# A change to a kernel

A Trainium2 kernel in raw Bass. Each change is traced through the code before it is run; then its result is given, and at the end why.

## The inputs

From the reference program:

~~~python
D_MODEL = 1024
BATCH = 1
SEQ = 512
DEPTH = 1
CHUNK = 64
HEAD_DIM = 64
SB_HEADS = 8
FOX_HEADS = 8
SB_WIDTH = SB_HEADS * HEAD_DIM
FOX_WIDTH = FOX_HEADS * HEAD_DIM
MIX_WIDTH = SB_WIDTH + FOX_WIDTH
FFN_HIDDEN = 2816
Q_BLOCK = 128
N_SUBLAYERS = 3
EPS = 1e-6
IN_COLS = 3 * SB_WIDTH + 4 * FOX_WIDTH + FOX_HEADS
kernel_name = 'hybrid_stickbreak_forgetting_macaron_block'
_drawn_inputs = setup_inputs
def setup_inputs(seed: int = 0) -> dict:
    key = jax.random.key(seed)
    ks = jax.random.split(key, 24)
    f32 = jnp.float32
    def nrm(k, shape, s):
        return jax.random.normal(k, shape, f32) * s
    def gain(k, shape):
        return 1.0 + 0.05 * jax.random.normal(k, shape, f32)
    d = D_MODEL
    return {
        'x': jax.random.normal(ks[0], (BATCH, SEQ, d), f32),
        'c': jax.random.normal(ks[1], (BATCH, d), f32),
        'w_ada': nrm(ks[2], (DEPTH, d, 3 * N_SUBLAYERS * d), 0.5 * d ** -0.5),
        'b_ada': nrm(ks[3], (DEPTH, 3 * N_SUBLAYERS * d), 0.02),
        'g_ffn1': gain(ks[4], (DEPTH, d)),
        'w_ffn1_up': nrm(ks[5], (DEPTH, d, 2 * FFN_HIDDEN), d ** -0.5),
        'w_ffn1_down': nrm(ks[6], (DEPTH, FFN_HIDDEN, d), FFN_HIDDEN ** -0.5),
        'g_mix': gain(ks[7], (DEPTH, d)),
        'w_in': nrm(ks[8], (DEPTH, d, IN_COLS), d ** -0.5),
        'b_forget': 2.0 + 0.5 * jax.random.normal(ks[9], (DEPTH, FOX_HEADS), f32),
        'g_fox_q': gain(ks[10], (DEPTH, HEAD_DIM)),
        'g_fox_k': gain(ks[11], (DEPTH, HEAD_DIM)),
        'g_sb_out': gain(ks[12], (DEPTH, SB_WIDTH)),
        'g_fox_out': gain(ks[13], (DEPTH, FOX_WIDTH)),
        'w_out': nrm(ks[14], (DEPTH, MIX_WIDTH, d), MIX_WIDTH ** -0.5),
        'g_ffn2': gain(ks[15], (DEPTH, d)),
        'w_ffn2_up': nrm(ks[16], (DEPTH, d, 2 * FFN_HIDDEN), d ** -0.5),
        'w_ffn2_down': nrm(ks[17], (DEPTH, FFN_HIDDEN, d), FFN_HIDDEN ** -0.5),
        'g_final': gain(ks[18], (d,)),
    }
def setup_inputs(seed=0):
    import zlib
    import numpy as np
    out = dict(_drawn_inputs(seed))
    spreads = {}
    factors = {'g_ffn1': 7.599,
     'g_mix': 3.992,
     'g_fox_q': 8.0,
     'g_fox_k': 8.0,
     'g_sb_out': 27.889,
     'g_fox_out': 42.478,
     'g_ffn2': 7.903}
    for name, (base, spread) in spreads.items():
        noise = np.random.default_rng([zlib.crc32(name.encode()), seed]).standard_normal(out[name].shape)
        drawn = base * np.exp(spread * noise) if base else spread * noise
        out[name] = __import__('jax').numpy.asarray(drawn.astype(out[name].dtype))
    for name, factor in factors.items():
        out[name] = (out[name] * factor).astype(out[name].dtype)
    return out
~~~

## The kernel

This version passes the check below. Parts that the changes do not touch are left out, as marked.

~~~python
from contextlib import ExitStack
import concourse.bass as bass
from concourse import mybir
ALU = mybir.AluOpType
ACT = mybir.ActivationFunctionType
F32 = mybir.dt.float32
F32R = mybir.dt.float32r
BF16 = mybir.dt.bfloat16
AX_X = mybir.AxisListType.X
EXP_LN_SET = "natural_log_exp_and_others"
P = 128
SEQ = 512
TB = SEQ // P
D = 1024
KC = D // P
FFN = 2816
FC = FFN // P
HD = 64
JOBS = 8
SBJ = 4
EPS = 1e-6
N_IDENT, N_CONSTS = 4, 15
NEG = -(2.0 ** 126)
WS = 1024
DOWN_PARTS = ((0, 8), (8, 8), (16, 6))
# ... lines 26 to 32 stand in the diff
T_DOWN1 = T_UP1 + 2 * FC
T_MIX = T_DOWN1 + 3 * KC
# ... lines 35 to 39 left out
RAW = 4
SPLIT = 2
# ... lines 42 to 105 left out
        c, part, half = queue[0]
# ... lines 107 to 153 left out
        before = units[p - 1] if p else None
# ... lines 155 to 214 left out
):
    ctx = ExitStack()
    with ctx:
        def sem(name):
            return ctx.enter_context(nc.semaphore(name))
# ... lines 220 to 226 left out
        def at(name, shape, dt, offset):
            return nc.alloc_sbuf_tensor_at(name, shape, dt, offset=slab_base + offset)
        def keep(name, shape, dt=F32):
            t = at(name, shape, dt, top[0])
            top[0] += size(shape, dt)
            return t
        slab_base = nc.sbuf_base - 207 * 1024
        xT = keep("xT", [P, KC, SEQ])
        w_raw = keep("w_raw", [P, RAW, WS])
        w_hi = keep("w_hi", [P, SPLIT, WS], F32R)
        w_lo = keep("w_lo", [P, SPLIT, WS], F32R)
        ident = keep("ident", [P, P])
        ident_bf = keep("ident_bf", [P, P], BF16)
# ... lines 240 to 242 left out
        ones = keep("ones", [P, 1])
        rowsel_f = keep("rowsel_f", [HD, JOBS])
        rowsel = keep("rowsel", [HD, JOBS], F32R)
        vcol = keep("vcol", [P, P])
# ... lines 247 to 253 stand in the diff
        small = keep("small", [P, 32])
        tmp_offset = top[0]
        tmp_a = keep("tmp_a", [P, 2, SEQ])
        tmp_b = keep("tmp_b", [P, 2, SEQ])
        tmp = at("tmp", [P, 4, SEQ], F32, tmp_offset)
        ssum = keep("ssum", [P, SEQ])
        rstd = keep("rstd", [P, SEQ])
        h_offset = top[0]
        h_hi = keep("h_hi", [P, KC, SEQ], F32R)
        h_lo = keep("h_lo", [P, KC, SEQ], F32R)
        region = top[0]
        hid_hi = at("hid_hi", [P, FC, SEQ], F32R, region)
# ... lines 266 to 279 stand in the diff
        v_hi = keep("v_hi", [P, 2, 2 * TB, 3, HD], F32R)
        v_lo = keep("v_lo", [P, 2, 2 * TB, 3, HD], F32R)
# ... lines 282 to 298 left out
        wf_lo = at("wf_lo", [P, KC * JOBS + P], F32R, beyond + 3 * SEQ * 4 + 1024)
        wf_raw = at("wf_raw", [P, KC, JOBS], F32, beyond + 3 * SEQ * 4 + 2048)
        assert top[0] <= 207 * 1024
# ... lines 302 to 318 stand in the diff
        w_hi_done, w_lo_done, w_used = sem("w_hi_done"), sem("w_lo_done"), sem("w_used")
        vec_turned, vec_cols = sem("vec_turned"), sem("vec_cols")
        cond_ready = sem("cond_ready")
# ... lines 322 to 328 stand in the diff
        mix_zero = sem("mix_zero")
        wf_split, wf_split_hi, f_logit, f_act, f_dve = (
            sem("wf_split"), sem("wf_split_hi"), sem("f_logit"), sem("f_act"), sem("f_dve"))
        chunk_hi, qk_ready, v_ready = (
            sem("chunk_hi"), sem("qk_ready"), sem("v_ready"))
        g_copy, g_exp, g_ln, g_ready = sem("g_copy"), sem("g_exp"), sem("g_ln"), sem("g_ready")
        s_done, relu_done, abs_done, eneg_done, e_ready, scan_done, d_ready, p_ready_sb = (
            sem("s_done"), sem("relu_done"), sem("abs_done"), sem("eneg_done"), sem("e_ready"),
# ... lines 337 to 350 left out
        up_v = [w.rearrange("o (k p) n -> (o p) k n", p=P) for w in (w_ffn1_up, w_ffn2_up)]
# ... lines 352 to 354 left out
        ada_v = w_ada.rearrange("o (k p) n -> (o p) k n", p=P)
        def col(row, n=1):
            return vcol[:, row:row + n]
        R_BADA, R_G = 0, (NADA, NADA + KC, NADA + 2 * KC)
        R_GO = NADA + 3 * KC
        R_C = R_GO + JOBS
        R_GQ, R_GK = R_C + KC, R_C + KC + 1
        def tile8(buf, slot, k=KC):
            return buf[:, slot, 0:WS].rearrange("p (k n) -> p k n", k=KC)[:, 0:k, :]
# ... lines 364 to 372 left out
            return [(0, slice(1, 5, 3), slice(0, 2)), (1, slice(1, 5, 3), slice(2, 4))]
# ... lines 374 to 380 stand in the diff
            what, n, _, _ = CHUNKS[ci]
# ... lines 382 to 401 left out
        block = ctx.enter_context(nc.Block())
# ... lines 403 to 443 left out
        def _(sp):
            def load_w(t, slot, dst, src):
                sp.wait_ge(w_lo_done, t - RAW + 1)
                sp.dma_start(dst, src).then_inc(w_in_sem[slot], 16)
            def load_up(ffn, base, f, j):
                for half in range(2):
# ... lines 450 to 484 stand in the diff
                for j in range(4):
# ... lines 486 to 491 left out
            for kind, n, _, tile in CHUNKS:
                if kind == "v":
                    c0 = (2 if n < 2 else 5) * 512 + (n % 2) * 256
# ... lines 495 to 497 left out
                else:
                    c0 = (3 * 512 if n >= SBJ else 0) + (n % SBJ) * P + {"q": 0, "k": 512, "g": 3 * 512}[kind]
# ... lines 500 to 520 left out
        def _(pe):
            mm = nc.tensor.matmul
            def three(dst, wh, wl, xh, xl, start, stop, skip=False):
                mm(dst, wh, xh, start=start, stop=False, skip_group_check=skip)
                mm(dst, wh, xl, start=False, stop=False, skip_group_check=skip)
                return mm(dst, wl, xh, start=False, stop=stop, skip_group_check=skip)
            def split_ready(t):
# ... lines 528 to 578 stand in the diff
                    split_ready(base + n)
                return three(bank[2 * (n % 2) + n // 2][:], tile8(hi, n % 2)[:, k, :], tile8(lo, n % 2)[:, k, :],
                             h_hi[:, k, :], h_lo[:, k, :], k == 0, k == KC - 1)
            def first_tiles(base, k, hi2, lo2):
                for n in range(4):
                    last = tile_chunk(base, n, k, hi2, lo2)
# ... lines 585 to 635 stand in the diff
                    n = 4 * i + j
                    pe.wait_ge(x_upd, n + KC - 1)
                    for part, (k0, nk) in enumerate(DOWN_PARTS):
                        t = T_DOWN1 + 3 * j + part
                        split_ready(12 * i + t)
                        if part == 2:
                            pe.wait_ge(hid_done, FC)
                        for k in range(nk):
                            last = three(bank[j % 2][:], tile8(w_hi, t % 2)[:, k, :], tile8(w_lo, t % 2)[:, k, :],
                                         hid_hi[:, k0 + k, :], hid_lo[:, k0 + k, :],
# ... lines 646 to 654 stand in the diff
                             h_hi[:, k, :], h_lo[:, k, :],
# ... lines 656 to 659 left out
            for step in STEPS:
# ... lines 661 to 722 left out
                elif kind == "turn":
# ... lines 724 to 730 left out
                        pe.wait_ge(pt_ready, unit - 1)
# ... lines 732 to 738 stand in the diff
                    last.then_inc(t_done, 1)
# ... lines 740 to 823 left out
        def _(act):
            a = nc.scalar.activation
            def split_hi(t, slot=None, raw=None, used=None):
# ... lines 827 to 836 left out
                else:
                    act.wait_ge(w_used, t - SPLIT + 1)
                a(w_hi[:, s, :], w_raw[:, r, :], ACT.Copy).then_inc(w_hi_done, 1)
            nc.scalar.preload_act_table_set(EXP_LN_SET)
            act.wait_ge(vec_zero, 1)
            for src, row, rows in ((c, R_C, KC), (b_ada, R_BADA, NADA), (g_ffn1, R_G[0], KC), (g_mix, R_G[1], KC),
                                   (g_ffn2, R_G[2], KC), (g_sb_out, R_GO, SBJ), (g_fox_out, R_GO + SBJ, SBJ)):
                act.dma_start(vecs[row:row + rows, :], src.rearrange("o (r p) -> (o r) p", p=P)).then_inc(vec_in, 16)
# ... lines 845 to 865 stand in the diff
                act.wait_ge(xn_done, n + 1)
                a(h_hi[:, k, :], tmp[:, k % 4, :], ACT.Identity,
                  bias=ada[:, 3 * KC * s + k:3 * KC * s + k + 1]).then_inc(h_hi_done, 1)
# ... lines 869 to 872 left out
                        split_first(T_UP2 + 3, w3_hi)
# ... lines 874 to 910 stand in the diff
                    split_hi(t + SPLIT, half, (2 * j + half + SPLIT) % RAW)
                    if half == 0:
                        a(tmp_a[:, j, :], bank[j][:], ACT.Silu).then_inc(silu_done, 1)
                hidden_high(f, j, hid0)
            def hidden_high(f, j, hid0):
# ... lines 916 to 929 stand in the diff
            with act.Fori(1, FC // 2) as i:
# ... lines 931 to 933 left out
            with act.Fori(0, 2) as i:
                for j in range(4):
                    for part in range(3):
                        t = T_DOWN1 + 3 * j + part
# ... lines 938 to 944 stand in the diff
            f_z, f_e = ssum[0:JOBS, :], nrm[0:JOBS, :]
# ... lines 946 to 1075 left out
            for n in range(KC):
                if n < 2:
                    split_hi(n + T_OUT + 4, used=n + T_OUT)
# ... lines 1079 to 1085 stand in the diff
            make_rstd(2)
            for h in range(2):
                act.wait_ge(row_done, h + 1)
                a(gate_row[:, 0, h * 512:(h + 1) * 512], bank[6 + h][:], ACT.Copy).then_inc(row_copied, 1)
# ... lines 1090 to 1125 left out
        def _(dve):
            v = nc.vector
            def split_lo(t, slot=None, raw=None):
# ... lines 1129 to 1131 left out
                v.tensor_tensor(w_lo[:, s, :], w_raw[:, r, :], w_hi[:, s, :].bitcast(F32), ALU.subtract)\
                    .then_inc(w_lo_done, 1)
            v.memset(vecs[:], 0.0).then_inc(vec_zero, 1)
            for buf in (wf_hi, wf_lo):
                v.memset(buf[:].bitcast(F32), 0.0).then_inc(wf_zero, 1)
            def ada_product(k, source, products):
                if k == 0:
                    ins = v.tensor_scalar(ada_acc[:], source, cond[:, 0:1], None, ALU.mult)
                else:
# ... lines 1141 to 1158 stand in the diff
            def x_normed(s, k):
                n = KC * s + k
                if k >= 4:
                    dve.wait_ge(h_done, n - 3)
                v.scalar_tensor_tensor(tmp[:, k % 4, :], xT[:, k, :], amp[:, k:k + 1], rstd[:], ALU.mult, ALU.mult)\
                    .then_inc(xn_done, 1)
            def h_low(n):
                s, k = divmod(n, KC)
                dve.wait_ge(h_hi_done, n + 1)
                v.scalar_tensor_tensor(h_lo[:, k, :], tmp[:, k % 4, :], ada[:, 3 * KC * s + k:3 * KC * s + k + 1],
                                       h_hi[:, k, :].bitcast(F32), ALU.add, ALU.subtract).then_inc(h_done, 1)
            def split_first_lo(t, hi, lo):
                dve.wait_ge(w_hi_done, t + 1)
                v.tensor_tensor(lo[:, t % SPLIT, :], w_raw[:, t % RAW, :], hi[:, t % SPLIT, :].bitcast(F32),
# ... lines 1173 to 1179 stand in the diff
                        h_low(KC * s + k - 1)
# ... lines 1181 to 1273 stand in the diff
            def hidden(base, f, j, hid0, first=False):
                dve.wait_ge(silu_done, hid0 + f + 1)
                dve.wait_ge(w_used, base + 2 * f + 2)
                if not first:
                    dve.wait_ge(hid_done, hid0 + f - 1)
                v.tensor_tensor(tmp_b[:, j, :], tmp_a[:, j, :], bank[2 + j][:], ALU.mult).then_inc(hid_f32, 1)
            with dve.Fori(0, UP_BLOCKS) as i:
                for q in range(4):
                    f, j = 4 * i + 2 + q, q % 2
                    for half in range(2):
                        block_product(i + B_LOOP, 2 * q + half)
# ... lines 1285 to 1291 stand in the diff
                    dve.wait_ge(scan_done, 5 * SBJ)
                v.memset(tmp_a[:, 1, :], 0.0).then_inc(sq_zero, 1)
# ... lines 1294 to 1301 stand in the diff
            v.tensor_copy(wf_hi[:, 0:KC * JOBS], wf_raw[:].rearrange("p k n -> p (k n)")).then_inc(wf_split_hi, 1)
            dve.wait_ge(wf_split_hi, 1)
            v.tensor_tensor(wf_lo[:, 0:KC * JOBS], wf_raw[:].rearrange("p k n -> p (k n)"),
# ... lines 1305 to 1311 stand in the diff
            with dve.Fori(0, 2) as i:
                for j in range(4):
                    n = 4 * i + j
                    for part in range(3):
                        t = T_DOWN1 + 3 * j + part
                        if part == 0:
                            add_squares(1, n, j)
# ... lines 1319 to 1325 stand in the diff
                                           gate[:, bass.ds(n, 1)], xT[:, bass.ds(n, 1), :], ALU.mult, ALU.add)\
                        .then_inc(x_upd, 1)
# ... lines 1328 to 1534 left out
~~~

## The check

Each version is built for the chip and then run in the instruction-level simulator with its race detector on. The run must end, and the outputs must be finite and agree with the reference within bounds. A version can fail by a data race, a semaphore race, a deadlock, NaN or inf, wrong values, a read of memory that it has not written, or a refusal by the build. The simulator fills memory that was never written with NaN and refuses most reads of bytes that still belong to an earlier tile.

## Change 1, to the kernel above

~~~diff
--- before.py
+++ after.py
@@ -26,7 +26,10 @@
 NAT_PARTS = ((0, 2), (2, 2), (4, 1), (5, 1)) + tuple((k, 2) for k in range(6, 22, 2))
 NADA = 9 * KC
 NBLOCK = 9
-B_SHIFT, B_SCALE, B_LOOP = 0, 1, 2
+B_LOOP = 2
+XR_BANK = (0, 1, 2, 3, 1, 3, 1, 3)
+PIECES = ((1, 0), (0, 0), (1, 1), (0, 1))
+SCALE_A, SHIFT_A, SCALE_B, SHIFT_B = range(4)
 UP_BLOCKS = (FC - 2) // 4
 DOWN_CHUNKS = (3, 3, 2, 0)
 T_UP1 = 0
@@ -247,7 +250,6 @@
         ada = keep("ada", [P, NADA])
         amp = keep("amp", [P, KC])
         gate = keep("gate", [P, KC])
-        first_bias = keep("first_bias", [P, 4])
         cond = keep("cond", [P, KC])
         gq8 = keep("gq8", [P, 1])
         b_f = keep("b_f", [JOBS, 1])
@@ -266,14 +268,13 @@
         hid_lo = at("hid_lo", [P, FC, SEQ], F32R, region + FC * SEQ * 4)
         ada_w = at("ada_w", [P, 2, D], F32, region + 2 * FC * SEQ * 4)
         ada_acc = at("ada_acc", [P, D], F32, region + 2 * FC * SEQ * 4 + 2 * D * 4)
-        x_nat = at("x_nat", [P, TB, D], F32, region)
-        xr = at("xr", [P, KC, SEQ], F32, region)
+        xr_nat = at("xr_nat", [P, TB, D], F32, region)
+        x_nat = at("x_nat", [P, TB, D], F32, region + TB * D * 4)
+        xr = at("xr", [P, KC, SEQ], F32, region + TB * D * 4)
         vecs = at("vecs", [P, P], F32, region + 109056)
-        ada_first = at("ada_first", [P, 2, KC, D], F32, region + TB * D * 4)
-        w2_hi = at("w2_hi", [P, SPLIT, WS], F32R, region + TB * D * 4 + 2 * KC * D * 4)
-        w2_lo = at("w2_lo", [P, SPLIT, WS], F32R, region + TB * D * 4 + 2 * KC * D * 4 + SPLIT * WS * 4)
-        w_first = [at(f"w_first{n}", [P, 1, WS], F32, region + (102400, 109568)[n]) for n in range(2)]
-        assert 102400 >= 2 * FC * SEQ * 4 + 3 * D * 4
+        ada_first = at("ada_first", [P, 4, KC, SEQ], F32, region + 2 * TB * D * 4)
+        w2_hi = at("w2_hi", [P, SPLIT, WS], F32R, region)
+        w2_lo = at("w2_lo", [P, SPLIT, WS], F32R, region + SPLIT * WS * 4)
         y = at("y", [P, TB, D], F32, h_offset)
         gfin_row = at("gfin_row", [P, D], F32, h_offset + TB * D * 4)
         top[0] = region
@@ -302,17 +303,15 @@
         assert region + 2 * FC * SEQ * 4 + 3 * D * 4 <= beyond + 3 * SEQ * 4
         bank = [ctx.enter_context(nc.psum_tensor(f"bank{i}", [P, SEQ], F32)) for i in range(8)]
         wf_zero = sem("wf_zero")
-        scale_in = [sem(f"scale_in{k}") for k in range(KC)]
-        shift_in = [sem(f"shift_in{k}") for k in range(KC)]
-        amp_done, xr_done, raw_hi, raw_done, first_used = (
-            sem("amp_done"), sem("xr_done"), sem("raw_hi"), sem("raw_done"), sem("first_used"))
-        bias_summed, bias_col = sem("bias_summed"), sem("bias_col")
+        piece_in = [[sem(f"piece{p}_in{n}") for n in range(KC // 2)] for p in range(4)]
+        nat_sq, nat_ln, nat_rstd, xr_scaled = sem("nat_sq"), sem("nat_ln"), sem("nat_rstd"), sem("xr_scaled")
+        xr_turned, xr_ready = sem("xr_turned"), sem("xr_ready")
+        ada_red, amp_done = sem("ada_red"), sem("amp_done")
         rowsel_done, sq_zero = sem("rowsel_done"), sem("sq_zero")
         cond_e, cond_1, cond_r = sem("cond_e"), sem("cond_1"), sem("cond_r")
         vec_zero, vec_in, fbias_in, wf_in = sem("vec_zero"), sem("vec_in"), sem("fbias_in"), sem("wf_in")
-        x_in = [sem("x_in0"), sem("x_in1")]
+        x_in = [sem(f"x_in{tb}") for tb in range(TB)]
         w_in_sem = [sem(f"w_loaded{i}") for i in range(RAW)]
-        w_first_in = [sem("w_first_in0"), sem("w_first_in1")]
         ada_in = [sem("ada_loaded0"), sem("ada_loaded1")]
         gfin_in = sem("gfin_in")
         consts = sem("consts")
@@ -322,7 +321,7 @@
         x_turned = sem("x_turned")
         x_upd, sq_done, sq_added = sem("x_upd"), sem("sq_done"), sem("sq_added")
         sum_done, ln_done, rstd_done = sem("sum_done"), sem("ln_done"), sem("rstd_done")
-        xn_done, h_full, h_hi_done, h_done = sem("xn_done"), sem("h_full"), sem("h_hi_done"), sem("h_done")
+        xn_done, h_hi_done, h_done = sem("xn_done"), sem("h_hi_done"), sem("h_done")
         ada_mul, ada_col, ada_out, coef = sem("ada_mul"), sem("ada_col"), sem("ada_out"), sem("coef")
         silu_done, hid_f32, hid_hi_done, hid_done = (
             sem("silu_done"), sem("hid_f32"), sem("hid_hi_done"), sem("hid_done"))
@@ -374,7 +373,7 @@
         def blocks(b, which):
             return b[:].rearrange("p (b n) -> p b n", n=P)[:, which, :]
         def landed(t, r):
-            return 4 * t + 16 - 4 * r - (16 if r < 2 else 0)
+            return 4 * t + 16 - 4 * r
         def norm_of(what, j):
             return [n for n, e in enumerate(NORMS) if e[0:2] == (what, j)][0]
         def chunk_read(ci):
@@ -450,35 +449,32 @@
                     load_w(base + 2 * f + half, 2 * j + half, tile8(w_raw, 2 * j + half),
                            up_v[ffn][:, :, bass.ds(f * P + half * FFN, P)])
             def load_up_first(n):
-                dst, landing = (tile8(w_first[n], 0), w_first_in[n]) if n < 2 else (tile8(w_raw, n), w_in_sem[n])
                 c0 = n // 2 * P + n % 2 * FFN
-                sp.dma_start(dst, up_v[0][:, :, c0:c0 + P]).then_inc(landing, 16)
+                sp.dma_start(tile8(w_raw, n), up_v[0][:, :, c0:c0 + P]).then_inc(w_in_sem[n], 16)
             def load_ada(block, k):
-                sp.wait_ge(ada_mul, KC * block + k - 1 - KC)
+                sp.wait_ge(ada_mul, KC * block + k - 1)
                 sp.dma_start(ada_w[:, k % 2, :], ada_v[:, k, bass.ds(block * D, D)]).then_inc(ada_in[k % 2], 16)
-            def load_first_block(block, half, landed):
-                for k in range(KC):
-                    sp.dma_start(ada_first[:, half, k, :], ada_v[:, k, block * D:(block + 1) * D])\
-                      .then_inc(landed[k], 16)
-            def load_x(half):
-                sp.dma_start(x_nat[:, :, half * 512:(half + 1) * 512],
-                             x.rearrange("o (t p) d -> (o p) t d", p=P)[:, :, half * 512:(half + 1) * 512])\
-                  .then_inc(x_in[half], 16)
-            load_x(0)
-            load_x(1)
-            load_first_block(B_SCALE, 0, scale_in)
+            def load_piece(p):
+                block, half = PIECES[p]
+                c0 = block * D + half * SEQ
+                for n in range(KC // 2):
+                    sp.dma_start(ada_first[:, p, 2 * n:2 * n + 2, :], ada_v[:, 2 * n:2 * n + 2, c0:c0 + SEQ])\
+                      .then_inc(piece_in[p][n], 16)
+            for tb in range(TB):
+                sp.dma_start(x_nat[:, tb, :], x[0, tb * P:(tb + 1) * P, :]).then_inc(x_in[tb], 16)
+            load_piece(SCALE_A)
+            load_piece(SHIFT_A)
             for n in range(4):
                 load_up_first(n)
-            load_first_block(B_SHIFT, 1, shift_in)
+            load_piece(SCALE_B)
+            load_piece(SHIFT_B)
             sp.dma_start(b_f[:], b_forget.rearrange("o h -> h o")).then_inc(fbias_in, 16)
             sp.dma_start(wf_raw[:], in_v[:, :, 7 * 512:7 * 512 + JOBS]).then_inc(wf_in, 16)
+            sp.wait_ge(ada_mul, 2 * KC)
             with sp.Fori(0, UP_BLOCKS) as i:
                 for q in range(4):
-                    if q == 1:
-                        sp.wait_ge(bias_summed, 2)
                     load_up(0, T_UP1, 4 * i + 2 + q, q % 2)
                     if q % 2:
-                        sp.wait_ge(w_used, 4)
                         for k in range(2 * q - 2, 2 * q + 2):
                             load_ada(i + B_LOOP, k)
             with sp.Fori(0, 2) as i:
@@ -528,51 +524,78 @@
                 pe.wait_ge(w_lo_done, t + 1)
             def sum_squares(s):
                 b = bank[3 if s == 2 else 6]
-                pe.wait_ge(sq_added, (KC + 1) * s + KC - 1)
+                pe.wait_ge(sq_added, (KC + 1) * s)
                 mm(b[:], ones[:, 0:1].broadcast_to([P, P]), ssum[:], start=True, stop=False)
-                pe.wait_ge(sq_done, KC * (s + 1))
+                pe.wait_ge(sq_done, KC * s)
                 mm(b[:], ones[:, 0:1].broadcast_to([P, P]), tmp_a[:, 1, :], start=False, stop=True)\
                     .then_inc(sum_done, 1)
-            def ada_direct(block, k, landed):
-                pe.wait_ge(landed[k], 16)
-                for j in range(KC):
-                    last = mm(bank[4][:, j:j + 1], ada_first[:, 1 - block, k, j * P:(j + 1) * P], cond[:, k:k + 1],
+            def scale_columns(p, k):
+                if k % 2 == 0:
+                    pe.wait_ge(piece_in[p][k // 2], 16)
+                for j in range(4):
+                    last = mm(bank[4 + p // 2][:, j:j + 1], ada_first[:, p, k, j * P:(j + 1) * P], cond[:, k:k + 1],
                               start=k == 0 and j == 0, stop=k == KC - 1, skip_group_check=True)
                 if k == KC - 1:
                     last.then_inc(ada_col, 1)
-            def ada_columns(products, read):
+            def shift_columns(p):
+                pe.wait_ge(ada_mul, KC * (p // 2 + 1))
+                for j in range(4):
+                    last = mm(bank[6 + p // 2][:, j:j + 1], ada_acc[:, p // 2 * SEQ + j * P:p // 2 * SEQ + (j + 1) * P],
+                              ones[:], start=True, stop=True)
+                last.then_inc(ada_col, 1)
+            def ada_turn(products, read):
                 pe.wait_ge(ada_mul, products)
                 pe.wait_ge(ada_out, read)
                 for j in range(KC):
-                    last = mm(bank[4][:, j:j + 1], ada_acc[:, j * P:(j + 1) * P], ones[:], start=True, stop=True)
+                    last = nc.tensor.transpose(bank[4 + j // 4][:, j % 4 * P:(j % 4 + 1) * P],
+                                               ada_acc[:, j * P:(j + 1) * P], ident[:])
                 last.then_inc(ada_col, 1)
             def warm(n):
                 for _ in range(n):
-                    mm(bank[3][:].rearrange("p (b n) -> p b n", n=P), ident_bf[:],
+                    mm(bank[5][:].rearrange("p (b n) -> p b n", n=P), ident_bf[:],
                        ident_bf[:].rearrange("p (o n) -> p o n", o=1).broadcast_to([P, 4, P]), start=True, stop=True)
+            def turn_x(k):
+                if k >= 4:
+                    pe.wait_ge(x_upd, k - 3)
+                for tb in range(TB):
+                    if k == 0:
+                        pe.wait_ge(x_in[tb], 16)
+                    last = nc.tensor.transpose(bank[k % 4][:, tb * P:(tb + 1) * P],
+                                               x_nat[:, tb, k * P:(k + 1) * P], ident[:])
+                last.then_inc(x_turned, 1)
+            def turn_xr(k):
+                if k < 4:
+                    pe.wait_ge(x_upd, k + 5)
+                else:
+                    pe.wait_ge(xr_ready, k - 1)
+                for tb in range(TB):
+                    if k == 0:
+                        pe.wait_ge(xr_scaled, tb + 1)
+                    last = nc.tensor.transpose(bank[XR_BANK[k]][:, tb * P:(tb + 1) * P],
+                                               xr_nat[:, tb, k * P:(k + 1) * P], ident[:])
+                last.then_inc(xr_turned, 1)
             pe.wait_ge(consts, N_IDENT)
-            for k in range(KC):
-                if k % 4 == 0:
-                    pe.wait_ge(x_in[k // 4], 16)
-                if k >= 2:
-                    pe.wait_ge(sq_done, k - 1)
-                for t in range(TB):
-                    last = nc.tensor.transpose(bank[k % 2][:, t * P:(t + 1) * P],
-                                               x_nat[:, t, k * P:(k + 1) * P], ident[:])
-                last.then_inc(x_turned, 1)
-                if k == 1:
-                    pe.wait_ge(vec_in, 16 * 11)
-                    nc.tensor.transpose(bank[7][:, 0:P], vecs[:], ident[:]).then_inc(vec_turned, 1)
-                if k == 2:
-                    pe.wait_ge(consts, N_CONSTS)
-                    pe.wait_ge(cond_ready, 1)
-                if k >= 3:
-                    ada_direct(B_SCALE, k - 3, scale_in)
-            sum_squares(0)
-            for k in range(KC - 3, KC):
-                ada_direct(B_SCALE, k, scale_in)
-                warm(2)
-            warm(10)
+            warm(12)
+            for k in range(3):
+                turn_x(k)
+            pe.wait_ge(vec_in, 16 * 11)
+            nc.tensor.transpose(bank[7][:, 0:P], vecs[:], ident[:]).then_inc(vec_turned, 1)
+            warm(2)
+            turn_x(3)
+            pe.wait_ge(cond_ready, 1)
+            for k in range(4, KC):
+                scale_columns(SCALE_A, k - 4)
+                warm(1)
+                turn_x(k)
+            for k in range(4, KC):
+                scale_columns(SCALE_A, k)
+                warm(1)
+                turn_xr(k - 4)
+            pe.wait_ge(consts, N_CONSTS)
+            shift_columns(SHIFT_A)
+            for k in range(4, 6):
+                turn_xr(k)
+            warm(4)
             def tile_chunk(base, n, k, hi2, lo2):
                 hi, lo = (w_hi, w_lo) if n < SPLIT else (hi2, lo2)
                 if k == 0:
@@ -585,51 +608,38 @@
                     if k == KC - 1:
                         last.then_inc(w_used, 1)
             def first_pair(f, k):
-                pe.wait_ge(raw_done, k + 1)
+                pe.wait_ge(h_done, k + 1)
                 for n in (2 * f, 2 * f + 1):
                     last = tile_chunk(T_UP1, n, k, w2_hi, w2_lo)
                     if k == KC - 1:
                         last.then_inc(w_used, 1)
-                    elif f == 1 and n == 3:
-                        last.then_inc(first_used, 1)
-            def shift_bias(f):
-                for n in (2 * f, 2 * f + 1):
-                    for k in range(KC):
-                        raw = tile8(w_first[n], 0) if n < 2 else tile8(w_raw, n)
-                        last = mm(bank[6 + f][:, n:n + 1], raw[:, k, :], ada[:, k:k + 1], start=n % 2 == 0 and k == 0,
-                                  stop=k == KC - 1, skip_group_check=True)
-                last.then_inc(bias_summed, 1)
-            for n in range(2):
-                for k in range(3):
-                    pe.wait_ge(raw_done, k + 1)
-                    tile_chunk(T_UP1, n, k, w2_hi, w2_lo)
-            for k in range(3):
+            for k in range(4):
+                first_pair(0, k)
+                if k < 2:
+                    turn_xr(6 + k)
+            for k in range(4):
+                if k == 0:
+                    pe.wait_ge(xr_ready, KC)
                 first_pair(1, k)
-            for k in range(3, KC):
+                scale_columns(SCALE_B, 2 * k)
+                scale_columns(SCALE_B, 2 * k + 1)
+            shift_columns(SHIFT_B)
+            for k in range(4, KC):
                 first_pair(0, k)
-            for k in range(3, KC):
                 first_pair(1, k)
-                if k == 4:
-                    ada_columns(KC, B_SCALE)
-                if k > 5:
-                    if k == 6:
-                        pe.wait_ge(ada_out, 2)
-                    shift_bias(k - 6)
-            def up_pair(base, f, j, hid0, fresh=False):
+            def up_pair(base, f, j, hid0):
                 for half in range(2):
                     split_ready(base + 2 * f + half)
                     if half == 0:
                         pe.wait_ge(hid_f32, hid0 + f - 1)
                     for k in range(KC):
-                        if fresh and half == 0:
-                            pe.wait_ge(h_done, k + 1)
                         last = three(bank[2 * half + j][:], tile8(w_hi, half)[:, k, :], tile8(w_lo, half)[:, k, :],
                                      h_hi[:, k, :], h_lo[:, k, :], k == 0, k == KC - 1)
                     last.then_inc(w_used, 1)
             with pe.Fori(0, UP_BLOCKS) as i:
                 for q in range(4):
-                    up_pair(T_UP1, 4 * i + 2 + q, q % 2, 0, q == 0)
-                ada_columns(KC * i + 2 * KC, i + B_LOOP)
+                    up_pair(T_UP1, 4 * i + 2 + q, q % 2, 0)
+                ada_turn(KC * i + 3 * KC, i + 4)
             pe.wait_ge(hid_done, FC - 1)
             with pe.Fori(0, 2) as i:
                 for j in range(4):
@@ -646,9 +656,10 @@
                                          part == 0 and k == 0, k0 + k == FC - 1)
                         last.then_inc(w_used, 1)
                         if j == 3 and part == 0:
-                            ada_columns(KC * i + (UP_BLOCKS + 2) * KC, i + B_LOOP + UP_BLOCKS)
+                            ada_turn(KC * i + (UP_BLOCKS + 3) * KC, i + 4 + UP_BLOCKS)
             sum_squares(1)
             pe.wait_ge(wf_split, 1)
+            pe.wait_ge(ada_out, NBLOCK + 2)
             for k in range(KC):
                 pe.wait_ge(h_done, KC + k + 1)
                 last = three(bank[5][:], wf_hi[:, k * JOBS:k * JOBS + P], wf_lo[:, k * JOBS:k * JOBS + P],
@@ -732,7 +743,7 @@
                     elif unit == 1:
                         pe.wait_ge(f_act, 1)
                     else:
-                        pe.wait_ge(ada_out, NBLOCK)
+                        pe.wait_ge(ada_out, NBLOCK + 2)
                     for b in range(4):
                         last = nc.tensor.transpose(bank[4 + unit % 2][:, b * P:(b + 1) * P],
                                                    tmp_b[:, unit % 2, b * P:(b + 1) * P], ident[:])
@@ -845,21 +856,32 @@
             for src, row in ((g_fox_q, R_GQ), (g_fox_k, R_GK)):
                 for h in range(2):
                     act.dma_start(vecs[row:row + 1, h * HD:(h + 1) * HD], src).then_inc(vec_in, 16)
-            for k in range(KC):
+            def square_nat(tb):
+                act.wait_ge(x_in[tb], 16)
+                a((tmp_a if tb % 2 == 0 else tmp_b)[:].rearrange("p b n -> p (b n)"), x_nat[:, tb, :], ACT.Square,
+                  accum_out=small[:, 16 + tb:17 + tb]).then_inc(nat_sq, 1)
+            def keep_x(k):
                 act.wait_ge(x_turned, k + 1)
-                a(xT[:, k, :], bank[k % 2][:], ACT.Copy).then_inc(x_upd, 1)
-                if k >= 2:
-                    act.wait_ge(sq_added, k - 1)
-                a(tmp_a[:, k % 2, :], bank[k % 2][:], ACT.Square).then_inc(sq_done, 1)
-                if k == 1:
-                    act.wait_ge(vec_turned, 1)
-                    a(vcol[:], bank[7][:, 0:P], ACT.Copy).then_inc(vec_cols, 1)
-                    act.wait_ge(vec_cols, 1)
-                    a(cond[:], col(R_C, KC), ACT.Exp, scale=-1.0).then_inc(cond_e, 1)
+                a(xT[:, k, :], bank[k % 4][:], ACT.Copy).then_inc(x_upd, 1)
+            for tb in range(TB):
+                if tb >= 2:
+                    act.wait_ge(nat_sq, tb - 1)
+                square_nat(tb)
+            act.wait_ge(nat_sq, TB)
+            a(small[:, 20:24], small[:, 16:20], ACT.Ln, bias=EPS, scale=1.0 / D).then_inc(nat_ln, 1)
+            act.wait_ge(nat_ln, 1)
+            a(small[:, 20:24], small[:, 20:24], ACT.Exp, scale=-0.5).then_inc(nat_rstd, 1)
+            keep_x(0)
+            act.wait_ge(vec_turned, 1)
+            a(vcol[:], bank[7][:, 0:P], ACT.Copy).then_inc(vec_cols, 1)
+            act.wait_ge(vec_cols, 1)
+            a(cond[:], col(R_C, KC), ACT.Exp, scale=-1.0).then_inc(cond_e, 1)
+            for k in range(1, KC):
+                keep_x(k)
             def make_rstd(s):
-                act.wait_ge(sum_done, s + 1)
+                act.wait_ge(sum_done, s)
                 a(rstd[:], bank[3 if s == 2 else 6][:], ACT.Ln, bias=EPS, scale=1.0 / D).then_inc(ln_done, 1)
-                act.wait_ge(ln_done, s + 1)
+                act.wait_ge(ln_done, s)
                 a(rstd[:], rstd[:], ACT.Exp, scale=-0.5).then_inc(rstd_done, 1)
             def make_h_chunk(s, k):
                 n = KC * s + k
@@ -874,37 +896,37 @@
             def split_first(t, hi):
                 act.wait_ge(w_in_sem[t % RAW], landed(t, t % RAW))
                 a(hi[:, t % SPLIT, :], w_raw[:, t % RAW, :], ACT.Copy).then_inc(w_hi_done, 1)
-            def raw_high(k):
-                act.wait_ge(xr_done, k + 1)
-                a(h_hi[:, k, :], xr[:, k, :], ACT.Copy, scale=amp[:, k:k + 1]).then_inc(raw_hi, 1)
+            def keep_xr(k):
+                act.wait_ge(xr_turned, k + 1)
+                if k == 0:
+                    act.wait_ge(x_turned, KC)
+                a(xr[:, k, :], bank[XR_BANK[k]][:], ACT.Copy).then_inc(xr_ready, 1)
             def split_up(n):
-                act.wait_ge(w_first_in[n] if n < 2 else w_in_sem[n], 16)
-                a((w_hi if n < 2 else w2_hi)[:, n % SPLIT, :], w_first[n][:, 0, :] if n < 2 else w_raw[:, n, :], ACT.Copy)\
-                    .then_inc(w_hi_done, 1)
-            def make_h_first(k):
+                act.wait_ge(w_in_sem[n], 16)
+                if n == 2:
+                    act.wait_ge(xr_turned, KC)
+                a((w_hi if n < 2 else w2_hi)[:, n % SPLIT, :], w_raw[:, n, :], ACT.Copy).then_inc(w_hi_done, 1)
+            def h_high(k):
                 act.wait_ge(xn_done, k + 1)
-                if k == KC - 1:
-                    act.wait_ge(w_used, 2 * SPLIT)
-                else:
-                    act.wait_ge(first_used, k + 1)
-                a(h_hi[:, k, :], xr[:, k, :], ACT.Identity, bias=ada[:, k:k + 1]).then_inc(h_hi_done, 1)
+                a(h_hi[:, k, :], tmp[:, k % 4, :], ACT.Copy).then_inc(h_hi_done, 1)
             def silu_first(f):
-                act.wait_ge(bias_col, f + 1)
-                a(tmp_a[:, f, :], bank[f][:], ACT.Silu, bias=first_bias[:, 2 * f:2 * f + 1]).then_inc(silu_done, 1)
-            make_rstd(0)
-            act.wait_ge(amp_done, 1)
-            raw_high(0)
-            raw_high(1)
+                act.wait_ge(w_used, 2 * f + 1)
+                act.wait_ge(h_done, KC)
+                a(tmp_a[:, f, :], bank[f][:], ACT.Silu).then_inc(silu_done, 1)
+            for k in range(4):
+                keep_xr(k)
             split_up(0)
-            raw_high(2)
+            h_high(0)
+            keep_xr(4)
+            h_high(1)
             split_up(1)
-            raw_high(3)
-            raw_high(4)
+            keep_xr(5)
+            h_high(2)
+            keep_xr(6)
+            h_high(3)
+            keep_xr(7)
             split_up(2)
-            raw_high(5)
-            raw_high(6)
             split_up(3)
-            raw_high(7)
             def up_chunk(base, f, j, hid0):
                 for half in range(2):
                     t = base + 2 * f + half
@@ -916,14 +938,12 @@
                 act.wait_ge(hid_f32, hid0 + f + 1)
                 a(hid_hi[:, bass.ds(f, 1), :], tmp_b[:, j:j + 1, :], ACT.Copy).then_inc(hid_hi_done, 1)
             nc.scalar.preload_act_table_set("silu_and_others")
+            for k in range(4, KC):
+                h_high(k)
             split_hi(2 * SPLIT, used=0)
-            for k in range(4):
-                make_h_first(k)
+            silu_first(0)
             split_hi(2 * SPLIT + 1, used=1)
-            make_h_first(4)
-            silu_first(0)
-            for k in range(5, KC):
-                make_h_first(k)
+            act.wait_ge(w_used, 4)
             hidden_high(0, 0, 0)
             silu_first(1)
             hidden_high(1, 1, 0)
@@ -938,7 +958,7 @@
                         split_hi(12 * i + t + SPLIT, (t + SPLIT) % SPLIT, (t + SPLIT) % RAW)
                     n = 4 * i + j
                     act.wait_ge(x_upd, n + KC + 1)
-                    act.wait_ge(sq_added, n + KC)
+                    act.wait_ge(sq_added, n + 1)
                     a(tmp_a[:, j % 2:j % 2 + 1, :], xT[:, bass.ds(n, 1), :], ACT.Square).then_inc(sq_done, 1)
             make_rstd(1)
             make_h(1)
@@ -1079,7 +1099,7 @@
                 elif n >= 4:
                     split_hi(n + T_OUT + SPLIT)
                 act.wait_ge(x_upd, n + 2 * KC + 1)
-                act.wait_ge(sq_added, n + 2 * KC + 1)
+                act.wait_ge(sq_added, n + KC + 2)
                 a(tmp_a[:, n % 2, :], xT[:, n, :], ACT.Square).then_inc(sq_done, 1)
             act.wait_ge(w_used, T_OUT + 4)
             split_first(T_UP2 + 2, w3_hi)
@@ -1141,18 +1161,41 @@
                     dve.wait_ge(ada_mul, products)
                     ins = v.scalar_tensor_tensor(ada_acc[:], source, cond[:, k:k + 1], ada_acc[:], ALU.mult, ALU.add)
                 ins.then_inc(ada_mul, 1)
-            def shift_product(k):
-                dve.wait_ge(shift_in[k], 16)
-                ada_product(k, ada_first[:, 1, k, :], k)
+            def shift_product(p, k):
+                c0 = p // 2 * SEQ
+                if k % 2 == 0:
+                    dve.wait_ge(piece_in[p][k // 2], 16)
+                if k == 0:
+                    ins = v.tensor_scalar(ada_acc[:, c0:c0 + SEQ], ada_first[:, p, 0, :], cond[:, 0:1], None, ALU.mult)
+                else:
+                    dve.wait_ge(ada_mul, KC * (p // 2) + k)
+                    ins = v.scalar_tensor_tensor(ada_acc[:, c0:c0 + SEQ], ada_first[:, p, k, :], cond[:, k:k + 1],
+                                                 ada_acc[:, c0:c0 + SEQ], ALU.mult, ALU.add)
+                ins.then_inc(ada_mul, 1)
+            def piece_sum(p):
+                block, half = PIECES[p]
+                c0 = block * KC + half * 4
+                dve.wait_ge(ada_col, p + 1)
+                v.tensor_tensor(ada[:, c0:c0 + 4], bank[4 + p // 2 + 2 * (p % 2)][:, 0:4], vcol[:, c0:c0 + 4], ALU.add)\
+                    .then_inc(ada_out, 1)
+            def first_amp(half):
+                dve.wait_ge(ada_out, 2 * half + 1)
+                v.scalar_tensor_tensor(amp[:, 4 * half:4 * half + 4], ada[:, KC + 4 * half:KC + 4 * half + 4], 1.0,
+                                       vcol[:, R_G[0] + 4 * half:R_G[0] + 4 * half + 4], ALU.add, ALU.mult)\
+                    .then_inc(amp_done, 1)
             def block_product(block, k):
                 dve.wait_ge(ada_in[k % 2], 64 * block + 16 * (k // 2) - 112)
-                ada_product(k, ada_w[:, k % 2, :], KC * block + k - KC)
+                ada_product(k, ada_w[:, k % 2, :], KC * block + k)
             def ada_sum(block, columns):
                 dve.wait_ge(ada_col, columns)
-                v.tensor_tensor(ada[:, bass.ds(KC * block, KC)], bank[4][:, 0:KC], vcol[:, bass.ds(KC * block, KC)], ALU.add)\
+                for half in range(2):
+                    v.tensor_reduce(small[:, 16 + 4 * half:20 + 4 * half],
+                                           bank[4 + half][:].rearrange("p (j n) -> p j n", n=P), AX_X, ALU.add).then_inc(ada_red, 1)
+                dve.wait_ge(ada_red, 2 * columns - 8)
+                v.tensor_tensor(ada[:, bass.ds(KC * block, KC)], small[:, 16:24], vcol[:, bass.ds(KC * block, KC)], ALU.add)\
                     .then_inc(ada_out, 1)
             def coefficients(s):
-                dve.wait_ge(ada_out, 3 * s + 2)
+                dve.wait_ge(ada_out, 3 * s + 4)
                 v.scalar_tensor_tensor(amp[:], ada[:, (3 * s + 1) * KC:(3 * s + 2) * KC], 1.0, col(R_G[s], KC),
                                        ALU.add, ALU.mult).then_inc(coef, 1)
                 dve.wait_ge(coef, s)
@@ -1173,7 +1216,7 @@
                                 ALU.subtract)\
                     .then_inc(w_lo_done, 1)
             def normed(s):
-                dve.wait_ge(rstd_done, s + 1)
+                dve.wait_ge(rstd_done, s)
                 for k in range(KC):
                     x_normed(s, k)
                     if k:
@@ -1181,93 +1224,77 @@
                     if s == 2 and k == 1:
                         split_first_lo(T_UP2 + 3, w3_hi, w3_lo)
                 h_low(KC * s + KC - 1)
-            for k in range(KC):
-                dve.wait_ge(sq_done, k + 1)
-                if k == 0:
-                    v.tensor_copy(ssum[:], tmp_a[:, 0, :]).then_inc(sq_added, 1)
-                elif k < KC - 1:
-                    dve.wait_ge(sq_added, k)
-                    v.tensor_tensor(ssum[:], ssum[:], tmp_a[:, k % 2, :], ALU.add).then_inc(sq_added, 1)
-                if k == 1:
-                    dve.wait_ge(cond_e, 1)
-                    v.tensor_scalar(cond[:], cond[:], 1.0, None, ALU.add).then_inc(cond_1, 1)
-                    dve.wait_ge(cond_1, 1)
-                    v.reciprocal(cond[:], cond[:]).then_inc(cond_r, 1)
-                    dve.wait_ge(cond_r, 1)
-                    dve.wait_ge(vec_cols, 1)
-                    v.tensor_tensor(cond[:], cond[:], col(R_C, KC), ALU.mult).then_inc(cond_ready, 1)
-                if k == 3:
-                    dve.wait_ge(consts, N_CONSTS)
-                    v.tensor_copy(rowsel[:], rowsel_f[:]).then_inc(rowsel_done, 1)
-            def raw_low(k):
-                dve.wait_ge(raw_hi, k + 1)
-                v.scalar_tensor_tensor(h_lo[:, k, :], xr[:, k, :], amp[:, k:k + 1], h_hi[:, k, :].bitcast(F32),
-                                       ALU.mult, ALU.subtract).then_inc(raw_done, 1)
             def split_up(n):
                 dve.wait_ge(w_hi_done, n + 1)
                 hi, lo = (w_hi, w_lo) if n < 2 else (w2_hi, w2_lo)
-                v.tensor_tensor(lo[:, n % SPLIT, :], w_first[n][:, 0, :] if n < 2 else w_raw[:, n, :],
-                                hi[:, n % SPLIT, :].bitcast(F32), ALU.subtract).then_inc(w_lo_done, 1)
-            def scaled(k):
-                dve.wait_ge(raw_done, k + 1)
-                v.tensor_scalar(xr[:, k, :], xr[:, k, :], amp[:, k:k + 1], None, ALU.mult).then_inc(xn_done, 1)
+                v.tensor_tensor(lo[:, n % SPLIT, :], w_raw[:, n, :], hi[:, n % SPLIT, :].bitcast(F32), ALU.subtract)\
+                    .then_inc(w_lo_done, 1)
+            def h_full(k):
+                dve.wait_ge(xr_ready, k + 1)
+                if k >= 4:
+                    dve.wait_ge(h_done, k - 3)
+                v.tensor_scalar(tmp[:, k % 4, :], xr[:, k, :], amp[:, k:k + 1], ada[:, k:k + 1], ALU.mult, ALU.add)\
+                    .then_inc(xn_done, 1)
             def h_low_first(k):
                 dve.wait_ge(h_hi_done, k + 1)
-                v.scalar_tensor_tensor(h_lo[:, k, :], xr[:, k, :], ada[:, k:k + 1], h_hi[:, k, :].bitcast(F32),
-                                       ALU.add, ALU.subtract).then_inc(h_done, 1)
+                v.tensor_tensor(h_lo[:, k, :], tmp[:, k % 4, :], h_hi[:, k, :].bitcast(F32), ALU.subtract)\
+                    .then_inc(h_done, 1)
             def hidden_first(f):
-                dve.wait_ge(bias_summed, f + 1)
-                v.tensor_copy(first_bias[:, 2 * f:2 * f + 2], bank[6 + f][:, 2 * f:2 * f + 2]).then_inc(bias_col, 1)
-                dve.wait_ge(bias_col, f + 1)
                 dve.wait_ge(silu_done, f + 1)
                 dve.wait_ge(w_used, 2 * f + 2)
-                v.scalar_tensor_tensor(tmp_b[:, f, :], bank[2 + f][:], first_bias[:, 2 * f + 1:2 * f + 2], tmp_a[:, f, :],
-                                       ALU.add, ALU.mult).then_inc(hid_f32, 1)
+                v.tensor_tensor(tmp_b[:, f, :], tmp_a[:, f, :], bank[2 + f][:], ALU.mult).then_inc(hid_f32, 1)
             def hidden_low(f, j, hid0):
                 dve.wait_ge(hid_hi_done, hid0 + f + 1)
                 v.tensor_tensor(hid_lo[:, bass.ds(f, 1), :], tmp_b[:, j:j + 1, :],
                                 hid_hi[:, bass.ds(f, 1), :].bitcast(F32), ALU.subtract).then_inc(hid_done, 1)
-            dve.wait_ge(rstd_done, 1)
+            dve.wait_ge(cond_e, 1)
+            v.tensor_scalar(cond[:], cond[:], 1.0, None, ALU.add).then_inc(cond_1, 1)
+            dve.wait_ge(cond_1, 1)
+            v.reciprocal(cond[:], cond[:]).then_inc(cond_r, 1)
+            dve.wait_ge(cond_r, 1)
+            dve.wait_ge(vec_cols, 1)
+            v.tensor_tensor(cond[:], cond[:], col(R_C, KC), ALU.mult).then_inc(cond_ready, 1)
+            dve.wait_ge(nat_rstd, 1)
+            for tb in range(TB):
+                v.tensor_scalar(xr_nat[:, tb, :], x_nat[:, tb, :], small[:, 20 + tb:21 + tb], None, ALU.mult)\
+                    .then_inc(xr_scaled, 1)
+            dve.wait_ge(consts, N_CONSTS)
+            v.tensor_copy(rowsel[:], rowsel_f[:]).then_inc(rowsel_done, 1)
+            dve.wait_ge(cond_ready, 1)
             for k in range(KC):
-                v.tensor_tensor(xr[:, k, :], xT[:, k, :], rstd[:], ALU.mult).then_inc(xr_done, 1)
-            ada_sum(B_SCALE, 1)
-            dve.wait_ge(ada_out, 1)
-            v.scalar_tensor_tensor(amp[:], ada[:, KC:2 * KC], 1.0, col(R_G[0], KC), ALU.add, ALU.mult).then_inc(amp_done, 1)
+                shift_product(SHIFT_A, k)
+            piece_sum(SCALE_A)
+            first_amp(0)
+            piece_sum(SHIFT_A)
             dve.wait_ge(amp_done, 1)
-            dve.wait_ge(xr_done, KC)
-            raw_low(0)
+            dve.wait_ge(ada_out, 2)
+            h_full(0)
+            h_full(1)
+            h_low_first(0)
             split_up(0)
-            raw_low(1)
             split_up(1)
-            raw_low(2)
-            raw_low(3)
+            h_full(2)
+            h_low_first(1)
+            h_full(3)
+            h_low_first(2)
+            h_low_first(3)
             split_up(2)
-            raw_low(4)
             split_up(3)
-            raw_low(5)
-            shift_product(0)
-            raw_low(6)
-            shift_product(1)
-            raw_low(7)
-            for k in range(2, KC):
-                shift_product(k)
-            ada_sum(B_SHIFT, 2)
-            dve.wait_ge(ada_out, 2)
-            scaled(0)
-            for k in range(1, 4):
-                scaled(k)
-                h_low_first(k - 1)
+            for k in range(KC):
+                shift_product(SHIFT_B, k)
+            piece_sum(SCALE_B)
+            first_amp(1)
+            piece_sum(SHIFT_B)
+            dve.wait_ge(amp_done, 2)
+            dve.wait_ge(ada_out, 4)
+            for k in range(4, KC):
+                h_full(k)
+                if k > 4:
+                    h_low_first(k - 1)
+            h_low_first(KC - 1)
             split_lo(2 * SPLIT)
-            scaled(4)
-            h_low_first(3)
             hidden_first(0)
-            scaled(5)
-            h_low_first(4)
             split_lo(2 * SPLIT + 1)
-            for k in range(6, KC):
-                scaled(k)
-                h_low_first(k - 1)
-            h_low_first(KC - 1)
             hidden_low(0, 0, 0)
             hidden_first(1)
             hidden_low(1, 1, 0)
@@ -1285,7 +1312,7 @@
                         split_lo(T_UP1 + 2 * f + half + SPLIT, half, (2 * j + half + SPLIT) % RAW)
                     hidden(T_UP1, f, j, 0)
                     hidden_low(f, j, 0)
-                ada_sum(i + B_LOOP, i + B_LOOP + 1)
+                ada_sum(i + B_LOOP, i + 5)
             def start_squares(s):
                 dve.wait_ge(hid_f32, FC)
                 if s == 2:
@@ -1294,8 +1321,8 @@
                 v.memset(ssum[:], 0.0).then_inc(sq_added, 1)
             def add_squares(s, n, j):
                 dve.wait_ge(sq_zero, s)
-                dve.wait_ge(sq_done, n + KC * s)
-                dve.wait_ge(sq_added, n + KC + (KC + 1) * (s - 1))
+                dve.wait_ge(sq_done, n + KC * (s - 1))
+                dve.wait_ge(sq_added, n + 1 + (KC + 1) * (s - 1))
                 v.tensor_tensor(ssum[:], ssum[:], tmp_a[:, (j + 1) % 2, :], ALU.add).then_inc(sq_added, 1)
             dve.wait_ge(wf_in, 16)
             dve.wait_ge(wf_zero, 2)
@@ -1305,7 +1332,7 @@
                             wf_hi[:, 0:KC * JOBS].bitcast(F32), ALU.subtract)\
                 .then_inc(wf_split, 1)
             g0 = 2 * KC
-            dve.wait_ge(ada_out, 3)
+            dve.wait_ge(ada_out, 5)
             v.tensor_scalar(gate[:], ada[:, g0:g0 + KC], 0.5, None, ALU.mult).then_inc(gacc_done, 1)
             start_squares(1)
             dve.wait_ge(gacc_done, 1)
@@ -1319,7 +1346,7 @@
                         if part < DOWN_CHUNKS[j]:
                             block_product(i + B_LOOP + UP_BLOCKS, sum(DOWN_CHUNKS[:j]) + part)
                         if j == 3 and part == 1:
-                            ada_sum(i + B_LOOP + UP_BLOCKS, i + B_LOOP + UP_BLOCKS + 1)
+                            ada_sum(i + B_LOOP + UP_BLOCKS, i + 5 + UP_BLOCKS)
                         split_lo(12 * i + t + SPLIT, (t + SPLIT) % SPLIT, (t + SPLIT) % RAW)
                     dve.wait_ge(w_used, 12 * i + T_DOWN1 + 3 * j + 3)
                     v.scalar_tensor_tensor(xT[:, bass.ds(n, 1), :], bank[j % 2][:].rearrange("p (o s) -> p o s", o=1),
~~~

### Trace

1. Hunks in order.
- Constants: `PIECES`, `XR_BANK` and piece indices added.
- `first_bias` dropped; `xr_nat` added; `x_nat`, `xr`, `ada_first`, `w2_*` moved; `w_first` dropped.
- Semaphores: `piece_in`, `nat_*`, `xr_*`, `ada_red` added, raw and bias ones dropped; `x_in` has four.
- `landed` loses its -16 for slots 0 and 1.
- SP: x by row block, four ada pieces, `wait_ge(ada_mul, 2 * KC)`; waits on `bias_summed` and `w_used` removed.
- PE: warm-up on bank 5, `turn_x`, `turn_xr`, `scale_columns`, `shift_columns`, `ada_turn` on banks 4 and 5, new first-tile order.
- ACT: `square_nat`, `keep_x`, `keep_xr`, `h_high`, `silu_first`.
- DVE: piece products, `piece_sum`, `first_amp`, reducing `ada_sum`, `h_full`; `sq_done`, `sq_added`, `rstd_done`, `ada_out` counts rebased.

2. Byte map from `region`: `xr_nat` 0 to 16384, `x_nat` and `xr` 16384 to 32768, `ada_first` 32768 to 98304 (four pieces of 16384), `w2_hi` 0 to 8192, `w2_lo` 8192 to 16384. Existing: `hid_hi` 0 to 45056, `hid_lo` 45056 to 90112, `ada_w` 90112 to 98304, `ada_acc` 98304 to 102400, `vecs` from 109056. `ada_acc` meets no piece. The overlaps are taken next.

3. Can `keep_xr(0)` overwrite `x_nat` under a reader? Readers are the ACT squares (waited by `nat_sq, TB`), the PE turns (`x_turned, KC`) and the DVE scaling. The last is behind `xr_turned`, whose producer waited for `xr_scaled` 1 to 4. Later `keep_xr` writes follow those waits on ACT. All three readers are ordered.

4. `w2_hi` over `xr_nat`: `if n == 2: act.wait_ge(xr_turned, KC)` precedes the write; `w2_lo` follows through `w_hi_done` 3. `hid_hi` f=0 over `w2_hi`: `act.wait_ge(w_used, 4)` comes before `hidden_high(0, 0, 0)`, and the fourth `w_used` is the last matmul of n=3. `hid_lo` f=0 lies in piece 0, read by PE much earlier than that count; matmuls complete in program order.

5. `ada_w` lies in piece 3 (81920 to 98304). SP's removed `w_used` wait guarded the old `w2`, which has gone elsewhere. The new `sp.wait_ge(ada_mul, 2 * KC)` covers all eight `SHIFT_B` products, the only readers.

6. Weight slots: each slot now takes its first tile through `w_in_sem[n]`. For t=4, r=0, `landed` gives 32, the second load; t=7, r=3 gives 32; t=9, r=1 gives 48. `load_w` for t=4 waits `w_lo_done` 1, after both split readers of slot 0. `shift_bias`, the other reader, is removed.

7. Ada counts. PE raises `ada_col` in order SCALE_A 1, SHIFT_A 2, SCALE_B 3, SHIFT_B 4; `piece_sum(p)` waits p+1. Banks: write `4 + p // 2` or `6 + p // 2`; read 4, 6, 5, 7 for p 0 to 3, a match. `ada_mul`: 8, then 16; block 2 ends at 24, `ada_turn(KC*i + 3*KC, i + 4)` asks 24 and 4. `ada_sum(2, 5)` waits `ada_col` 5 and `ada_red` 2. Block 6 leaves `ada_out` 9; block 7 needs products 64 and read 9, and 16+48 is 64; block 8 ends at 11, equal to `NBLOCK + 2`. `coefficients(1)` needs block 4, 7; s=2 needs block 7, 10; the gate needs block 2, 5. All agree.

8. `load_ada(2, 2)` waits 17, the product of k=0 in that block; `ada_product` k=1 waits 17. `ada_in` begins at 16 for block 2. SP's q=3 loads k=6 behind 21, product 4 in DVE's q=2, which needs only tiles loaded earlier. `small[:, 16:24]` is rewritten only after `ada_col`, whose producer waited on the previous `ada_out`.

9. PSUM banks. `turn_x(4)` reuses bank 0 with `x_upd` 1. `turn_xr(0)` waits `x_upd` 5, so `keep_x(4)` has read bank 0. `turn_xr(4)` takes bank 1 with `xr_ready` 3, past `keep_xr(1)`; k=5 takes bank 3 with 4; k=6 bank 1 with 5; k=7 bank 3 with 6. `first_pair(0, 0)` writes banks 0 and 2; `turn_xr(5)` already waited `xr_ready` 4. `first_pair(1, 0)` takes banks 1 and 3 after `xr_ready` 8. Bank 7 for SHIFT_B follows `cond_ready`, which needed `vec_cols`. Bank 5 for the forget logits is behind `ada_out` 11.

10. `scale_columns` starts only at k=0, j=0. The Trainium skill says the first flag clears the whole bank's bits over the quadrants, so columns 1 to 3 overwrite at k=0 and add after. In bank 5 no warm-up intervenes after SCALE_B starts.

11. Does the ACT/DVE/PE startup wait in a circle? `cond_ready` needs only turns 0 to 2, the vector turn and `keep_x(0)`. ACT's `keep_xr(6)` sits before `h_high(3)`; its turn follows `first_pair(0, 0)`, needing `h_done` 1 and `w_lo_done` 2, both earlier in DVE. `keep_xr(7)` needs `h_done` 2. `h_high(4)` needs SCALE_B, which needs `h_done` 4 and `w_lo_done` 4; DVE issues these first. `split_lo(4)` needs `split_hi(4)`, after `h_high(7)`. No circle.

12. `tmp`: squares write it before `nat_rstd`; `h_full(k)` waits `h_done` k-3; `silu_first` writes slot f after `h_done, KC`; `hidden_first` writes slot 2+f after `silu_done`. Bank reads: silu of bank 0 at `w_used` 1, bank 1 at 3; the products at 2 and 4.

13. Square counts: the old first norm gave seven `sq_added` and eight `sq_done`. Now s=1 yields one memset and eight adds, 9, as `sum_squares(1)` waits; ACT's n+1 and later n+10 are the old values less 7. `sum_done`, `rstd_done` drop by one consistently.

14. `warm(12)` now runs after `consts, N_IDENT` only, and reads `ident_bf`; formerly warm-ups followed `N_CONSTS`. Are the first four constants both identities? The writers are left out. Four increments fit two per identity, but the printed lines do not prove it.

15. Operands: `tensor_reduce` reads one PSUM view [P, 4, 128] into [P, 4] SBUF; `piece_sum` has one PSUM input; the fp32 transposes go to PSUM. `accum_out` lands in [P, 1] columns before `Ln`, ordered by `nat_sq, TB`. Dropped and added semaphores both number 25, and space shrinks.

16. No fault is established. The riskiest new access is `keep_xr` over `x_nat`, closed by `act.wait_ge(x_turned, KC)` with the `xr_scaled` chain; the residual doubt is `ident_bf` in step 14, which would appear first as a race or unwritten read. The version is expected to pass.

Verdict before the run: it passes the check (chance of passing: 80 in 100).

### Result

The version passed the check. It also gave the right result on a Trainium2 chip.

## Why change 1 passed

A near version failed with a data race:

~~~text
PsumBankConflict: PSUM bank conflict (core 0): PE WRITE(bank1) and the earlier Activation READ(bank1) both use PSUM bank 1, partitions 0-31, and nothing orders them: the earlier instruction is Activation instruction #29 and engine PE is only synchronized with Activation instructions through #28.
Prior Instruction I-4718 : ACT Activation wait:S[xr_turned]>=2 out=[dt.float32@xr_82_set+512:[[4096, 128], [1, 512]]] in=[dt.float32@bank1_set:[[512, 128], [1, 512]], 0, 1, 0] func=ActivationFunctionType.Copy  update:S[xr_ready]++1
[cut]
~~~

From that version to this one:

~~~diff
--- before.py
+++ after.py
@@ -568,5 +568,5 @@
                     pe.wait_ge(x_upd, k + 5)
                 else:
-                    pe.wait_ge(xr_ready, k - 3)
+                    pe.wait_ge(xr_ready, k - 1)
                 for tb in range(TB):
                     if k == 0:
~~~

The place that could most easily break is the reuse of two PSUM banks in `turn_xr`. With `XR_BANK = (0, 1, 2, 3, 1, 3, 1, 3)`, the last four turns write banks 1, 3, 1, 3 while ACT is still copying earlier chunks out in `keep_xr`.

The earlier readers are `keep_xr(1)`, `keep_xr(3)`, `keep_xr(4)` and `keep_xr(5)`, finished at `xr_ready` 2, 4, 5 and 6. The line `pe.wait_ge(xr_ready, k - 1)` gives 3, 4, 5, 6 for k = 4 to 7, so each is covered, the last three exactly.

The near version waits `xr_ready, k - 3`: 1, 2, 3, 4, short every time. At k = 4 it knows only `keep_xr(0)`. The message agrees: the unordered read is in `bank1`, waits `S[xr_turned]>=2` and writes `xr` at +512, which is `keep_xr(1)`; it is Activation instruction #29, with PE synchronized through #28. The PE write is then likely `turn_xr(4)`; its id is not printed.

The deciding rule is in the message, and the Trainium skill's PSUM page agrees: TensorE writing a bank and quadrant while ScalarE reads it is a collision, an error with wrong data. The near version on a chip: not run.

The trace in hindsight. The forecast was right. Step 9 decided it: it recounted the four `xr_ready` waits as 3, 4, 5 and 6 against banks 1, 3, 1 and 3, the very line the near version weakens. Step 16 named `keep_xr` over `x_nat` as the riskiest access; that is a real overlap and its wait closes it, but the near version's failure lies in the bank reuse of step 9. Step 14 rested on left-out lines, the writers behind `consts`; the pass settles, for the simulator, that `ident_bf` is written before `warm(12)` reads it. The separate chip run gave the right result.

To carry over. When a change rotates transposes through fewer PSUM banks than there are chunks, find for each reuse the chunk that last held the bank and check that the wait count reaches the end of that chunk's read, trip by trip.
